# A change to a kernel

A Trainium2 kernel in raw Bass. Each change is traced through the code before it is run; then its result is given, and at the end why.

## The inputs

From the reference program:

~~~python
D_MODEL = 1024
BATCH = 1
SEQ = 256
DEPTH = 2
N_MIXERS = 2
N_META = 16
RWKV_HEAD = 64
RWKV_HEADS = D_MODEL // RWKV_HEAD
DECAY_LORA = max(32, int(round(1.8 * D_MODEL ** 0.5 / 32)) * 32)
AAA_LORA = max(32, int(round(1.8 * D_MODEL ** 0.5 / 32)) * 32)
GATE_LORA = max(32, int(round(0.6 * D_MODEL ** 0.8 / 32)) * 32)
GN_EPS = 64e-5
ATT_HEADS = 16
ATT_KV_HEADS = 4
ATT_HEAD_DIM = D_MODEL // ATT_HEADS
ATT_GROUP = ATT_HEADS // ATT_KV_HEADS
WINDOW = 128
ATT_BLOCK = 128
QKV_WIDTH = (ATT_HEADS + 2 * ATT_KV_HEADS) * ATT_HEAD_DIM
N_BUCKETS = 32
MAX_DISTANCE = 128
N_EXPERTS = 64
TOP_K = 8
N_GROUPS = 8
TOPK_GROUPS = 4
EXPERT_FF = 256
SHARED_FF = 256
ROUTED_SCALE = 2.5
MOE_BLOCK = 256
DEEPNORM_ALPHA = (2 * DEPTH) ** 0.25
DEEPNORM_BETA = (8 * DEPTH) ** -0.25
LN_EPS = 1e-5
N_RWKV_LAYERS = (DEPTH + 1) // 2
N_ATT_LAYERS = DEPTH // 2
kernel_name = 'hybrid_rwkv7_swa_sink_moe_deepnorm'
F32 = jnp.float32
~~~

The reference program's inputs, by name, type and shape:

~~~text
x: float32 [1, 256, 1024]
meta: float32 [16, 1024]
rel_bias: float32 [32, 16]
rwkv_mu: float32 [1, 6, 1024]
rwkv_w0: float32 [1, 1024]
rwkv_w1: float32 [1, 1024, 64]
rwkv_w2: float32 [1, 64, 1024]
rwkv_a0: float32 [1, 1024]
rwkv_a1: float32 [1, 1024, 64]
rwkv_a2: float32 [1, 64, 1024]
rwkv_g1: float32 [1, 1024, 160]
rwkv_g2: float32 [1, 160, 1024]
rwkv_k_k: float32 [1, 1024]
rwkv_k_a: float32 [1, 1024]
rwkv_r_k: float32 [1, 16, 64]
rwkv_w_r: float32 [1, 1024, 1024]
rwkv_w_k: float32 [1, 1024, 1024]
rwkv_w_v: float32 [1, 1024, 1024]
rwkv_w_o: float32 [1, 1024, 1024]
rwkv_lnx_g: float32 [1, 1024]
rwkv_lnx_b: float32 [1, 1024]
attn_w_qkv: float32 [1, 1024, 1536]
attn_b_qkv: float32 [1, 1536]
attn_sinks: float32 [1, 16]
attn_w_o: float32 [1, 1024, 1024]
attn_b_o: float32 [1, 1024]
ln_mix_g: float32 [2, 1024]
ln_mix_b: float32 [2, 1024]
ln_ffn_g: float32 [2, 1024]
ln_ffn_b: float32 [2, 1024]
moe_router: float32 [2, 1024, 64]
moe_bias: float32 [2, 64]
moe_w_gate: float32 [2, 64, 1024, 256]
moe_w_up: float32 [2, 64, 1024, 256]
moe_w_down: float32 [2, 64, 256, 1024]
shared_w_gate: float32 [2, 1024, 256]
shared_w_up: float32 [2, 1024, 256]
shared_w_down: float32 [2, 256, 1024]
~~~

## The kernel

This version passes the check below. Parts that the changes do not touch are left out, as marked.

~~~python
from contextlib import ExitStack
import numpy as np
import concourse.bass as bass
from concourse import mybir
ALU = mybir.AluOpType
ACT = mybir.ActivationFunctionType
AX = mybir.AxisListType
F32 = mybir.dt.float32
I32 = mybir.dt.int32
D = 1024
SEQ = 256
META = 16
T = SEQ + META
P = 128
KC = D // P
TILES = [(0, 128), (128, 128), (256, 16)]
NT = len(TILES)
HEADS = 16
# ... lines 19 to 24 stand in the diff
GLORA = 160
GN_EPS = 64e-5
LN_EPS = 1e-5
EXP_HALF = float(np.exp(-0.5))
ALPHA = float((2 * 2) ** 0.25)
# ... lines 30 to 35 left out
TOPK = 8
# ... lines 37 to 40 left out
SCALE = 2.5
SLOTS = 64
# ... lines 43 to 49 stand in the diff
SLOT = 2048
OUT_OF_RANGE = 65536.0
HIDDEN = -1.0e30
BIASLEN = 2 * T
class Steps:
    def __init__(self, sem, order):
        self.sem, self.first, self.units, n = sem, {}, dict(order), 0
        for name, units in order:
            self.first[name] = n
            n += units
        self.total, self.done = n, 0
    def index(self, name, u=0):
        assert 0 <= u < self.units[name], (name, u)
        return self.first[name] + u
    def at(self, name, u=None):
        return self.sem, self.index(name, self.units[name] - 1 if u is None else u) + 1
    def step(self, name, u=0):
        assert self.index(name, u) == self.done, (name, u, self.index(name, u), self.done)
        self.done += 1
        return self.sem, 1
    def end(self):
        return self.sem, self.total
# ... lines 72 to 82 left out
def hybrid_trunk(nc, I, out):
    with ExitStack() as ctx:
        def sb(name, shape, dt=F32):
            return ctx.enter_context(nc.sbuf_tensor(name, shape, dt))
        def sem(name):
            return ctx.enter_context(nc.semaphore(name))
        ps = ctx.enter_context(nc.psum_tensor("ps", [P, 8, 512], F32))
        ring = sb("ring", [P, RING, SLOT])
        h = sb("h", [P, NT, D])
        lnrow = sb("lnrow", [P, 2, D])
        router = sb("router", [P, 2, KC, E])
        rbias = sb("rbias", [P, 2, E])
        ident = sb("ident", [P, P])
# ... lines 96 to 104 stand in the diff
        up16d = sb("up16d", [P, P])
        low16 = sb("low16", [P, P])
        lowoff = sb("lowoff", [P, P])
        before = sb("before", [P, P])
        notfirst = sb("notfirst", [P, T])
        small = sb("small", [P, 256])
        eps = sb("eps", [P, 2])
# ... lines 112 to 125 left out
        hrows_d = [nc.dram_tensor(f"hrows{l}", (2 * T, D // 2), F32, kind="Internal").ap() for l in range(2)]
# ... lines 127 to 134 left out
        ln_loaded = sem("ln_loaded")
# ... lines 136 to 141 left out
        routed_loaded = [[sem(f"routed_loaded{t}_{j}") for j in range(TOPK // 2)] for t in range(NT - 1)]
        out_stored = sem("out_stored")
# ... lines 144 to 174 left out
        def rw_order(t, who):
# ... lines 176 to 187 left out
                      "dve": [(f"kv_{t}", live)]}[who]
# ... lines 189 to 213 stand in the diff
        moe_dve = [Steps(sem(f"route_dve{l}"),
                         [("zero", 2), ("hT", KC), ("choice", 1), ("top2", 24), ("gs", 1), ("rank", 15), ("keep", 1),
                          ("hide", 1), ("mask", 2), ("top8", 6), ("sel", 2), ("sm", 2), ("g0", 1), ("gsum", 1),
# ... lines 217 to 226 stand in the diff
        def heads_in(k):
# ... lines 228 to 233 left out
        for k in range(len(BATCHES)):
# ... lines 235 to 244 left out
            if k:
# ... lines 246 to 255 stand in the diff
        slot_count = [0] * (3 * SETS)
        slot_free = [None] * (3 * SETS)
        landed = {}
# ... lines 259 to 263 left out
        def slot3(s, k=KC):
            return ring[:, s, :].rearrange("p (k n) -> p k n", k=k)
# ... lines 266 to 294 left out
        plan("rwkv", "g2", s, [(ring[:, s, 0:1024], I["rwkv_g2"][0, 0:P]),
                               (ring[0:GLORA - P, s, 1024:2048], I["rwkv_g2"][0, P:GLORA])], rp.at("g"))
        m_slot, kv_slot = s, (n - 1) % RING
        slot_free[m_slot], slot_free[kv_slot] = rp.at(f"s_{NCH - 2}"), rv.at(f"sp_{NCH - 2}")
# ... lines 299 to 305 stand in the diff
                plan(f"moe{l}", f"sh{j}_{l}", 3 + j, [(ring[:, 3 + j, :], w[l].rearrange("(p k) n -> p (k n)", k=KC))],
                     moe_pe[l].at("sg"))
            plan(f"moe{l}", f"sh2_{l}", 5,
                 [(ring[:, 5, :], I["shared_w_down"][l].rearrange("(p j) n -> p (j n)", j=2))], moe_pe[l].at("sd"))
        class Main:
            onehot, values, index = sem("onehot_made"), sem("values_picked"), sem("index_ready")
# ... lines 312 to 353 left out
        A = [view(2176 * i, KC, T) for i in range(10)]
        kkn, cum = A[0], A[9]
        xx, zT = A[1], A[1]
        rT, kT, vT, wT, aT, gT = A[4], A[5], A[6], A[7], A[8], A[9]
        PEX, PIN, PMX = A[2], A[7], A[3]
        bT, bonus, yT = A[8], A[3], A[1]
# ... lines 360 to 364 left out
        UX = 21760 + 2048
# ... lines 366 to 373 left out
        S = [view(UX + 9 * 512 + 256 + 512 * i, PAIRS, HD) for i in range(2)]
# ... lines 375 to 379 left out
        facc = view(2 * 2176, NT, D)
# ... lines 381 to 389 left out
        few_o = [view(UX, D, rows=META), view(25440, D, rows=META)]
# ... lines 391 to 394 left out
        stat = small[:, 184:184 + 36].rearrange("p (t s) -> p t s", t=NT)
        mv = small[:, 220:226].rearrange("p (t s) -> p t s", t=NT)
        std = small[:, 226:229]
        rstd = small[:, 229:232]
# ... lines 399 to 410 left out
        def psum_of(steps, name, u=0):
            return ps[:, steps.index(name, u) % 8, :]
        def bank_free(eng, steps, evac, name, u=0):
# ... lines 414 to 416 left out
            for nm, first in steps.first.items():
                if first <= i < first + steps.units[nm]:
                    eng.wait_ge(*evac(nm, i - first))
        def r_evac(nm, u):
            base = nm.split("_")[0]
            if base == "ba" and not one_block(int(nm[-1])):
# ... lines 423 to 430 stand in the diff
                return rv.at("bonus", u)
            if nm == "mean":
                return rv.at("ym", u)
# ... lines 434 to 442 stand in the diff
                if nm == "lg":
# ... lines 444 to 476 left out
        macc = view(2176, NT, D)
# ... lines 478 to 516 left out
        rt = [view(17000, TOPK, D), view(5248, TOPK, D)]
        few = view(25192, D)
# ... lines 519 to 535 left out
        aacc = view(20750, NT, D)
# ... lines 537 to 563 left out
        def column(array, e, width=1):
# ... lines 565 to 646 left out
        def pe_expert(pe, L, l, e, this=True):
# ... lines 648 to 677 left out
        def act_expert(act, L, e, this=True):
# ... lines 679 to 706 left out
        def dve_expert(dve, L, e, this=True):
# ... lines 708 to 885 left out
        def _(sp):
# ... lines 887 to 897 left out
            for l in range(2):
# ... lines 899 to 905 left out
                for t in range(NT - 1):
                    for j in range(TOPK // 2):
                        sp.dma_start(rt[t][:, 2 * j:2 * j + 2, :], rv3[P * t:P * t + P, 2 * j:2 * j + 2, :])\
                            .then_inc(routed_loaded[t][j], 16)
# ... lines 910 to 921 stand in the diff
            nc.gpsimd.memset(ident[:, :], 0.0).then_inc(*consts.step("ones", 0))
# ... lines 923 to 935 left out
            def select(m, blk, op, base, cm, pattern, fill=0.0):
                v = m if blk is None else m.rearrange("p (b n) -> p b n", n=blk)
                nc.gpsimd.affine_select(out=v, in_=v, compare_op=op, fill=fill, base=base, pattern=pattern,
                                        channel_multiplier=cm).then_inc(made, 1)
                count[0] += 1
                pool.wait_ge(made, count[0])
# ... lines 942 to 956 left out
            select(lowoff[:, :], HALF, ALU.is_ge, -HALF, 1, [[-HALF, P // HALF], [0, HALF]])
            select(notfirst[:, 0:256], CHUNK, ALU.is_gt, 0, 0, [[0, 256 // CHUNK], [1, CHUNK]])
# ... lines 959 to 966 stand in the diff
            def load_ln(g, b):
                pool.dma_start(lnrow[:, 0, :], row(g)).then_inc(ln_loaded, 16)
                pool.dma_start(lnrow[:, 1, :], row(b)).then_inc(ln_loaded, 16)
            load_ln(I["ln_mix_g"][0], I["ln_mix_b"][0])
            pool.wait_ge(*rv.at("bias"))
# ... lines 972 to 1039 left out
        def _(pe):
            mm_ = nc.tensor.matmul
            def need(name):
                s, v, slot = landed[name]
                pe.wait_ge(s, v)
                return slot
# ... lines 1046 to 1048 left out
            def R(name, u=0):
                return start(rp, r_evac, name, u)
# ... lines 1051 to 1085 left out
            def head_sums(name, src, steps, ready):
                b = R(name)
# ... lines 1088 to 1101 stand in the diff
            for j in range(4):
                b = R("bias", j)
                mm_(b[0:HEADS, 0:T], relt[:, :], onehot[:, j // 2, T * (j % 2):T * (j % 2) + T], start=True,
                    stop=True).then_inc(*rp.step("bias", j))
# ... lines 1106 to 1155 left out
            for t, (r0, n) in enumerate(TILES):
# ... lines 1157 to 1245 left out
                for name, parts in (("m", 1), ("kv", 2)):
                    banks = [R(f"{name}_{t}", j) for j in range(len(live))]
                    for pr in range(PAIRS):
                        for part in range(parts):
                            for j, b in enumerate(banks):
                                rows = slice(CHUNK * j, CHUNK * j + CHUNK)
# ... lines 1252 to 1264 left out
            for c in range(C8):
                pe.wait_ge(*rv.at(f"y_{NCH - 1}"))
                b = R("mean", c)
                mm_(b[:, 0:T], headones[:, :], yT[:, c, :], start=True, stop=True).then_inc(*rp.step("mean", c))
# ... lines 1269 to 1292 stand in the diff
                for k in range(KC):
                    b = start(st, ev, "hT", k)
                    for t, (r0, n) in enumerate(TILES):
# ... lines 1296 to 1321 left out
                for u in range(6):
                    r0, n = TILES[u // 2]
# ... lines 1324 to 1329 left out
                pe.wait_ge(*moe_act[l].end())
# ... lines 1331 to 1333 left out
                pe.wait_ge(few_loaded, 16 * (l + 1))
# ... lines 1335 to 1340 stand in the diff
                return start(ap, a_evac, name, u)
# ... lines 1342 to 1350 left out
            for t in range(NT - 1):
                r0, n = TILES[t]
# ... lines 1353 to 1497 left out
        def _(act):
            A_ = nc.scalar.activation
            def got(name, u=0, st=rp):
                act.wait_ge(*st.at(name, u))
                return psum_of(st, name, u)
# ... lines 1503 to 1518 left out
            for c in range(C8):
                b = got("k", c)[:, 0:T]
                nc.scalar.copy(kT[:, c, :], b)
                nc.scalar.activation(kkn[:, c, :], b, ACT.Copy, scale=param(PKK, c))
                A_(tmpN(c), b, ACT.Square, scale=param(PKK, c)).then_inc(*ra.step("k", c))
# ... lines 1524 to 1530 stand in the diff
                act.wait_ge(*rv.at("cumx", c))
                A_(PMX[:, c, :], PMX[:, c, :], ACT.Exp, scale=-EXP_HALF).then_inc(*ra.step("pm", c))
            for c in range(C8):
                A_(PIN[:, c, :], cum[:, c, :], ACT.Exp, scale=EXP_HALF).then_inc(*ra.step("pi", c))
# ... lines 1535 to 1547 left out
            for t, (r0, n) in enumerate(TILES):
# ... lines 1549 to 1564 left out
                for pair in range(pairs_of(t)):
                    both = (2 * pair, 2 * pair + 1)
# ... lines 1567 to 1593 left out
                    for g in both:
# ... lines 1595 to 1599 left out
                        nc.scalar.copy(bT[hr, prs, cols], by_pair).then_inc(*ra.step(nm))
# ... lines 1601 to 1620 stand in the diff
                for t, (r0, n) in enumerate(TILES):
                    nc.scalar.copy(stage[0:n, t, :].rearrange("p (k m) -> p k m", k=KC),
                                   h[0:n, t, :].rearrange("p (m k) -> p k m", k=KC)).then_inc(staged, 1)
                rows = hrows_d[l].rearrange("(t r) d -> t (r d)", r=2)
# ... lines 1625 to 1628 left out
                for t, (r0, n) in enumerate(TILES):
                    b = got("lg", t, moe_pe[l])
                    A_(score[0:n, t, :], b[0:n, 0:E], ACT.Sigmoid).then_inc(*sa.step("sc", t))
                for j in range(2):
                    b = got("sg", j, moe_pe[l])
                    A_(shid[:, j, :], b[:, 0:T], ACT.Silu).then_inc(*sa.step("sg", j))
                act.wait_ge(*moe_dve[l].end())
# ... lines 1636 to 1642 stand in the diff
            def bias_rows(dst, t, j, keys, plane, heads):
                first = TILES[t][0] - TILES[j][0] - TILES[j][1] + T + keys.start
                act.dma_start(dst, bass.AP(biasd.tensor, plane * BIASLEN + first,
                                           heads + [[1, keys.stop - keys.start]])).then_inc(bias_loaded, 16)
            real, meta = slice(0, P - META), slice(P - META, P)
            for par in range(2):
                heads = [[4 * BIASLEN, PAIRS], [1, META]]
                rows = hank[2][:, par, :]
# ... lines 1651 to 1690 left out
            for k, (t, g) in enumerate(BATCHES):
# ... lines 1692 to 1703 left out
                if t == 2:
                    nc.scalar.copy(turned_of(k)[0:META, 2, :, :], b[0:META, 0:256].rearrange("p (i m) -> p i m", i=2))\
                        .then_inc(*aa.step(f"pt{k}"))
                else:
                    nc.scalar.copy(turned_of(k)[:, t, :, :], b.rearrange("p (i m) -> p i m", i=4))\
                        .then_inc(*aa.step(f"pt{k}"))
# ... lines 1710 to 1726 stand in the diff
            V = nc.vector
            def got(name, u=0, st=rp):
                dve.wait_ge(*st.at(name, u))
                return psum_of(st, name, u)
# ... lines 1731 to 1736 stand in the diff
            def mixes(m):
# ... lines 1738 to 1754 left out
                V.tensor_copy(brow[:, j // 2, T * (j % 2):T * (j % 2) + T], got("bias", j)[0:HEADS, 0:T])\
# ... lines 1756 to 1777 left out
                                       op0=ALU.mult, op1=ALU.mult).then_inc(*rv.step("rk", c))
# ... lines 1779 to 1785 stand in the diff
            for c in range(C8):
                dve.wait_ge(*rv.at("b", c))
                V.scalar_tensor_tensor(out=zT[:, c, :], in0=kkn[:, c, :], scalar=-1.0, in1=PMX[:, c, :],
# ... lines 1789 to 1835 left out
            for t, (r0, n) in enumerate(TILES):
# ... lines 1837 to 1852 left out
                for pair in range(pairs_of(t)):
                    both = (2 * pair, 2 * pair + 1)
# ... lines 1855 to 1896 left out
                for j in range(len(live)):
                    V.tensor_copy(KVS[j], got(f"kv_{t}", j).rearrange("p (c m) -> p c m", c=PAIRS))\
# ... lines 1899 to 1961 stand in the diff
                def fin(ins, name, u=0):
                    ins.then_inc(*st.step(name, u))
                    dve.wait_ge(*st.at(name, u))
                V.memset(score, 0.0).then_inc(*st.step("zero", 0))
# ... lines 1966 to 2033 left out
                for u in range(6):
                    r0, n = TILES[u // 2]
                    cs = slice(512 * (u % 2), 512 * (u % 2) + 512)
# ... lines 2037 to 2043 left out
                es = end_dve[l]
                for half in range(2):
                    dve.wait_ge(*end_pe[l].at("few", half))
                    cs = slice(512 * half, 512 * half + 512)
# ... lines 2048 to 2060 stand in the diff
            for t in range(NT - 1):
                V.tensor_copy(hank[t][:, :, 0], sinks).then_inc(*av.step("sink", t))
# ... lines 2063 to 2100 left out
            for k, (t, g) in enumerate(BATCHES):
# ... lines 2102 to 2116 left out
                V.reciprocal(rden[k % 2][:, 0:heads_in(k)], dens[k % 2][:, 0:heads_in(k)]).then_inc(*av.step(f"den{k}"))
                if k:
                    normalised(k - 1)
# ... lines 2120 to 2155 stand in the diff
        'rwkv_g1', 'rwkv_g2', 'rwkv_k_k', 'rwkv_k_a', 'rwkv_r_k', 'rwkv_w_r', 'rwkv_w_k', 'rwkv_w_v', 'rwkv_w_o',
        'rwkv_lnx_g', 'rwkv_lnx_b', 'attn_w_qkv', 'attn_b_qkv', 'attn_sinks', 'attn_w_o', 'attn_b_o', 'ln_mix_g',
# ... lines 2158 to 2171 left out
    out = nc.dram_tensor("out_0", (1, SEQ, D), _mybir.dt.float32, kind="ExternalOutput").ap()
# ... lines 2173 to 2175 left out
~~~

## The check

Each version is built for the chip and then run in the instruction-level simulator with its race detector on. The run must end, and the outputs must be finite and agree with the reference within bounds. A version can fail by a data race, a semaphore race, a deadlock, NaN or inf, wrong values, a read of memory that it has not written, or a refusal by the build. The simulator fills memory that was never written with NaN and refuses most reads of bytes that still belong to an earlier tile.

## Change 1, to the kernel above

~~~diff
--- before.py
+++ after.py
@@ -19,6 +19,7 @@
 HD = 64
 PAIRS = HEADS // 2
 CHUNK = 32
+QUARTER = T // 4
 HALF = 16
 NCH = -(-T // CHUNK)
 LORA = 64
@@ -43,7 +44,6 @@
 UNROLL = 8
 HEAD = 5
 TAIL = 3
-LN_STEPS = 8
 ARENA = 30400
 SETS = 4
 RING = 6
@@ -96,9 +96,9 @@
         anti = sb("anti", [P, P])
         allones = sb("allones", [P, P])
         headones = sb("headones", [P, P])
-        headcol = sb("headcol", [P, 2 * (KC - 1) + HEADS])
-        headrow = sb("headrow", [HEADS, D])
-        headnorm = sb("headnorm", [HEADS, T])[:, :]
+        headcol = sb("headcol", [P, 2 * (KC - 1) + 2 * HEADS])
+        headrow = sb("headrow", [P, D])
+        headnorm = sb("headnorm", [P, QUARTER])[:, :]
         up16 = sb("up16", [P, P])
         up32 = sb("up32", [P, P])
         up32d = sb("up32d", [P, P])
@@ -189,25 +189,30 @@
             if t == NT - 1 and who != "act":
                 o += state_order(NCH - 1, who)
             return o
+        LN_TILE = (("st0", 1), ("st1", 1), ("mv", 1), ("sub", 1), ("rec", 1), ("out", 1))
+        def ln_steps(t, halves=True):
+            return [(f"{n}_{t}", u) for n, u in (((("res0", 1),) + LN_TILE[0:1] + (("res1", 1),) + LN_TILE[1:])
+                                                 if halves else (("res0", 1),) + LN_TILE)]
         C8 = KC
         rp = Steps(sem("rwkv_pe"), [("xT", C8), ("par", 1), ("wh", 1), ("k", C8), ("bias", 4), ("w", C8),
                                     ("ah", 1), ("n2s", 1), ("a", C8), ("r", C8), ("n2", C8), ("v", C8),
                                     ("bon", C8), ("gh", 2), ("g", C8)]
                    + per_tile(lambda t: rw_order(t, "pe"))
-                   + [("mean", C8), ("vars", 1), ("var", C8), ("o", 9)])
+                   + [("mean", C8), ("vars", 4), ("var", C8), ("o0", 2), ("fw", 1), ("o1_0", 1), ("o1_1", 1)])
         ra = Steps(sem("rwkv_act"), [("xT", C8), ("wh", 1), ("k", C8), ("w", C8), ("ah", 1), ("n2s", 1),
                                      ("a", C8), ("pm", C8), ("pi", C8), ("pp", C8), ("k2t", C8), ("r", C8),
                                      ("v", C8), ("gh", 2), ("g", C8)]
                    + per_tile(lambda t: rw_order(t, "act"))
-                   + [("ysq", C8), ("std", 1), ("few", 4), ("ln", 1)])
+                   + [("ysq", C8), ("std", 1), ("std0", 1), ("fw", 4), ("std2", 1), ("std1", 1)])
         rv = Steps(sem("rwkv_dve"), [("pad", 1)] + [s for c in range(C8) for s in ((f"xx{c}", 1), (f"mix1_{c}", 1))]
                    + [("par", 1), ("omk", 1), ("mix2", C8), ("mix4", C8), ("mix0", C8), ("bias", 4),
                       ("cum", C8), ("cumx", C8), ("mix3", C8), ("rnm", 1), ("rn", 1), ("k2", C8), ("rk", C8),
                       ("mix5", C8), ("kk", C8), ("b", C8), ("z", C8), ("pc", 2), ("bh", C8), ("rh", C8),
                       ("bonus", C8), ("s0", 1)]
                    + per_tile(lambda t: rw_order(t, "dve"))
-                   + [("ym", C8), ("yr", 1), ("yn", C8), ("yb", C8), ("yo", C8), ("res", 9),
-                      ("ln", LN_STEPS)])
+                   + [("ym", C8), ("yr", 1)]
+                   + [(f"{n}{c}", 1) for c in range(C8) for n in ("yn", "yb", "yo")]
+                   + ln_steps(0) + ln_steps(2, False) + ln_steps(1))
         moe_pe = [Steps(sem(f"route_pe{l}"), [("hT", KC), ("lg", NT), ("sg", 4), ("pos", 4), ("sd", 6)])
                   for l in range(2)]
         moe_act = [Steps(sem(f"route_act{l}"), [("sc", NT), ("sg", 2)]) for l in range(2)]
@@ -217,10 +222,14 @@
                           ("grec", 2), ("g1", 1),
                           ("g2", 1), ("kr", 3), ("kr2", 1), ("dest", 3), ("tok", 3), ("pos", 3), ("pos2", 1),
                           ("max", 1), ("maxi", 1), ("sd", 6)]) for l in range(2)]
-        end_act = [Steps(sem(f"combine_act{l}"), [("ln", 1)]) for l in range(2)]
-        end_pe = [Steps(sem(f"combine_pe{l}"), [("few", 2)]) for l in range(2)]
-        end_dve = [Steps(sem(f"combine_dve{l}"), [("few", 2), ("sum", TOPK * (NT - 1)), ("ln", LN_STEPS)])
-                   for l in range(2)]
+        ON_PE, ON_DVE_FIRST, ON_DVE_LAST = (0, 1, 3, 5), (2, 4), (6, 7)
+        NORM = ("st0", "st1", "mv", "sub", "rec", "out")
+        def norm_steps(t):
+            return [(f"{n}_{t}", 1) for n in NORM]
+        end_act = [Steps(sem(f"combine_act{l}"), [("std2", 1), ("std0", 1), ("std1", 1)]) for l in range(2)]
+        end_pe = [Steps(sem(f"combine_pe{l}"), [("few", 2), ("sum0", 2), ("sum1", 2)]) for l in range(2)]
+        end_dve = [Steps(sem(f"combine_dve{l}"), [("few", 2)] + norm_steps(2) + [("sum0", 6)] + norm_steps(0)
+                         + [("sum1", 6)] + norm_steps(1)) for l in range(2)]
         NK = [128, 256, 272]
         BATCHES = [(2, 0)] + [(t, g) for t in (1, 0) for g in range(KV)]
         LAST = len(BATCHES) - 1
@@ -246,10 +255,6 @@
                 ab_pe += [(f"pv{k - 1}", 1)]
                 ab_dve += [(f"nm{k - 1}", 1)]
         ab_pe += [("o1_0", 1), (f"pv{LAST}", 1), ("o1_1", 1), ("oT0", 2), ("fw", 1), ("o0_0", 1), ("o0_1", 1)]
-        LN_TILE = (("st0", 1), ("st1", 1), ("mv", 1), ("sub", 1), ("rec", 1), ("out", 1))
-        def ln_steps(t, halves=True):
-            return [(f"{n}_{t}", u) for n, u in (((("res0", 1),) + LN_TILE[0:1] + (("res1", 1),) + LN_TILE[1:])
-                                                 if halves else (("res0", 1),) + LN_TILE)]
         ab_act += [("oT0", 2), ("std1", 1), ("fw", 4), ("std2", 1), ("std0", 1)]
         ab_dve += [(f"nm{LAST}", 1)] + ln_steps(1) + ln_steps(2, False) + ln_steps(0)
         ap, aa, av = (Steps(sem("attn_pe"), ab_pe), Steps(sem("attn_act"), ab_act), Steps(sem("attn_dve"), ab_dve))
@@ -299,7 +304,7 @@
         n += 2
         for q in range(4):
             plan("rwkv", f"o{q}", n % RING, [(slot3(n % RING), w_nat(I["rwkv_w_o"][0], 256 * q, 256))],
-                 rp.at("o"))
+                 rp.at("o1_0" if q < 2 else "o1_1"))
             n += 1
         def plan_shared(l):
             for j, w in enumerate((I["shared_w_gate"], I["shared_w_up"])):
@@ -423,8 +428,6 @@
                 return rv.at(nm.replace("ba", "off"), u)
             if nm in rv.first and (nm not in ra.first):
                 return rv.at(nm, u)
-            if nm == "n2":
-                return rv.at("kk", u)
             if nm in ("xT", "r", "k", "v", "wh", "w", "ah", "a", "gh", "g", "n2s") or nm.startswith("tr"):
                 return ra.at(nm, u)
             if nm == "bon":
@@ -434,9 +437,15 @@
             if nm == "vars":
                 return ra.at("std")
             if nm == "var":
-                return rv.at("yn", u)
-            if nm == "o":
-                return rv.at("res", u)
+                return rv.at(f"yn{u | 3}")
+            if nm == "n2":
+                return rv.at("kk", u | 3)
+            if nm == "fw":
+                return ra.at("fw")
+            if nm == "o0":
+                return rv.at(f"res{u}_0")
+            if nm in ("o1_0", "o1_1"):
+                return rv.at(f"res{nm[3]}_1")
             return ra.at(nm, u)
         def m_evac(l):
             def f(nm, u):
@@ -910,12 +919,12 @@
                 if l == 0:
                     static("attn")
             o = out[0]
-            sp.wait_ge(*end_dve[1].at("ln", LN_STEPS - 3))
+            sp.wait_ge(*end_dve[1].at("out_2"))
+            sp.dma_start(o[2 * P - META:SEQ, :], h[0:16, 2, :]).then_inc(out_stored, 16)
+            sp.wait_ge(*end_dve[1].at("out_0"))
             sp.dma_start(o[0:P - META, :], h[META:P, 0, :]).then_inc(out_stored, 16)
-            sp.wait_ge(*end_dve[1].at("ln", LN_STEPS - 2))
+            sp.wait_ge(*end_dve[1].at("out_1"))
             sp.dma_start(o[P - META:2 * P - META, :], h[:, 1, :]).then_inc(out_stored, 16)
-            sp.wait_ge(*end_dve[1].at("ln", LN_STEPS - 1))
-            sp.dma_start(o[2 * P - META:SEQ, :], h[0:16, 2, :]).then_inc(out_stored, 16)
             sp.wait_ge(out_stored, 48)
         @block.gpsimd
         def _(pool):
@@ -959,8 +968,10 @@
             select(notfirst[:, 256:T], None, ALU.is_gt, 0, 0, [[1, T - 256]])
             nc.gpsimd.memset(headcol[0:HD, 2 * (KC - 1):2 * (KC - 1) + 1], 1.0)
             nc.gpsimd.memset(headcol[HD:P, 2 * (KC - 1) + 1:2 * (KC - 1) + 2], 1.0)
-            select(headrow[:, :], None, ALU.is_ge, 0, -HD, [[1, D]])
-            select(headrow[:, :], None, ALU.is_ge, HD - 1, HD, [[-1, D]])
+            for j in range(4):
+                rows = headrow[32 * j:32 * j + 32, :]
+                select(rows, None, ALU.is_ge, 0, -HD, [[1, D]])
+                select(rows, None, ALU.is_ge, HD - 1, HD, [[-1, D]])
             select(few_sum, None, ALU.is_ge, 0, 1, [[-TOPK, META]])
             select(few_sum, None, ALU.is_ge, TOPK - 1, -1, [[TOPK, META]])
             pool.nop().then_inc(*consts.step("made"))
@@ -1088,14 +1099,22 @@
                 for c in range(C8):
                     pe.wait_ge(*steps.at(ready, c))
                     first = 2 * (KC - 1 - c)
-                    m = mm_(b[0:HEADS, 0:T], headcol[:, first:first + HEADS], src(c), start=(c == 0),
-                            stop=(c == C8 - 1))
-                m.then_inc(*rp.step(name))
+                    for j in range(4):
+                        m = mm_(b[32 * j:32 * j + 32, 0:QUARTER], headcol[:, first:first + 32],
+                                src(c)[:, QUARTER * j:QUARTER * j + QUARTER], start=(c == 0), stop=(c == C8 - 1),
+                                tile_position=(0, 32 * j))
+                        if c == C8 - 1 and (j == 3 or rp.units[name] == 4):
+                            m.then_inc(*rp.step(name, j if rp.units[name] == 4 else 0))
             def to_channels(name):
-                for c in range(C8):
-                    b = R(name, c)
-                    mm_(b[:, 0:T], headrow[:, P * c:P * c + P], headnorm, start=True, stop=True)\
-                        .then_inc(*rp.step(name, c))
+                for first in (0, 4):
+                    banks = [R(name, first + j) for j in range(4)]
+                    for c in range(4):
+                        for j, b in enumerate(banks):
+                            m = mm_(b[:, QUARTER * c:QUARTER * c + QUARTER],
+                                    headrow[32 * j:32 * j + 32, P * (first + c):P * (first + c) + P],
+                                    headnorm[32 * j:32 * j + 32, :], start=True, stop=True, tile_position=(32 * j, 0))
+                            if c == 3:
+                                m.then_inc(*rp.step(name, first + j))
             lora_in("w", 1, lambda k: rv.at(f"mix1_{k}"))
             proj("k", 2)
             pe.wait_ge(hidden_row, 1)
@@ -1269,24 +1288,28 @@
             head_sums("vars", lambda c: A[0][:, c, :], ra, "ysq")
             pe.wait_ge(*rv.at("yr"))
             to_channels("var")
-            pe.wait_ge(*rv.at("yo"))
-            def out_projection(steps, group, src, slots):
+            def out_weights(half):
+                s = need(f"o{2 * half}")
+                assert need(f"o{2 * half + 1}") == s + 1
+                return ring[:, s:s + 2, :]
+            both = [(R("o0", half), out_weights(half)) for half in range(2)]
+            for c in range(C8):
+                pe.wait_ge(*rv.at(f"yo{c}"))
+                for half, (b, w) in enumerate(both):
+                    m = mm_(b, yT[:, c, 0:P], w[:, :, 256 * c:256 * c + 256], start=(c == 0), stop=(c == C8 - 1))
+                    if c == C8 - 1:
+                        m.then_inc(*rp.step("o0", half))
+            b = R("fw")
+            for c in range(C8):
                 for q in range(4):
-                    s = need(f"{slots}{q}")
-                    for t in range(NT - 1):
-                        r0 = TILES[t][0]
-                        b = group("o", 2 * q + t)
-                        for c in range(C8):
-                            m = mm_(b[:, 0:256], src[:, c, r0:r0 + P], slot3(s)[:, c, :], start=(c == 0),
-                                    stop=(c == C8 - 1))
-                        m.then_inc(*steps.step("o", 2 * q + t))
-                b = group("o", 8)
+                    m = mm_(b[32 * q:32 * q + META, 0:256], yT[:, c, TILES[-1][0]:T],
+                            slot3(landed[f"o{q}"][2])[:, c, :], start=(c == 0), stop=(c == C8 - 1))
+            m.then_inc(*rp.step("fw"))
+            for half in range(2):
+                b, w = R(f"o1_{half}"), out_weights(half)
                 for c in range(C8):
-                    for q in range(4):
-                        m = mm_(b[32 * q:32 * q + META, 0:256], src[:, c, TILES[-1][0]:T],
-                                slot3(landed[f"{slots}{q}"][2])[:, c, :], start=(c == 0), stop=(c == C8 - 1))
-                m.then_inc(*steps.step("o", 8))
-            out_projection(rp, R, yT, "o")
+                    m = mm_(b, yT[:, c, P:2 * P], w[:, :, 256 * c:256 * c + 256], start=(c == 0), stop=(c == C8 - 1))
+                m.then_inc(*rp.step(f"o1_{half}"))
             def moe(l, prev_dve):
                 st, ev = moe_pe[l], m_evac(l)
                 pe.wait_ge(*prev_dve.end())
@@ -1335,6 +1358,14 @@
                 for half in range(2):
                     mm_(ps[0:META, 6 + half, :], few_sum, few[:, 512 * half:512 * half + 512], start=True,
                         stop=True).then_inc(*end_pe[l].step("few", half))
+                for t in range(NT - 1):
+                    for k in ON_PE:
+                        pe.wait_ge(routed_loaded[t][k // 2], 16 * (l + 1))
+                        for half in range(2):
+                            m = mm_(ps[:, 2 * t + half, :], ident[:, :], rt[t][:, k, 512 * half:512 * half + 512],
+                                    start=(k == ON_PE[0]), stop=(k == ON_PE[-1]))
+                            if k == ON_PE[-1]:
+                                m.then_inc(*end_pe[l].step(f"sum{t}", half))
             moe(0, rv)
             pe.wait_ge(*end_dve[0].end())
             def G(name, u=0):
@@ -1524,7 +1555,7 @@
             for c in range(C8):
                 A_(wT[:, c, :], got("w", c)[:, 0:T], ACT.Sigmoid, bias=param(PW0, c)).then_inc(*ra.step("w", c))
             nc.scalar.copy(ahid, got("ah")[0:LORA, 0:T]).then_inc(*ra.step("ah"))
-            A_(headnorm, got("n2s")[0:HEADS, 0:T], ACT.Sqrt).then_inc(*ra.step("n2s"))
+            A_(headnorm, got("n2s")[:, 0:QUARTER], ACT.Sqrt).then_inc(*ra.step("n2s"))
             for c in range(C8):
                 A_(aT[:, c, :], got("a", c)[:, 0:T], ACT.Sigmoid, bias=param(PA0, c)).then_inc(*ra.step("a", c))
             for c in range(C8):
@@ -1601,20 +1632,25 @@
                 for j in range(len(carried(t))):
                     nc.scalar.copy(M[j], got(f"m_{t}", j).rearrange("p (c m) -> p c m", c=PAIRS))\
                         .then_inc(*ra.step(f"m_{t}", j))
+            A_(small[:, 250:251], eps[:, 0:1], ACT.Sqrt)
             for c in range(C8):
                 act.wait_ge(*rv.at("ym", c))
                 A_(A[0][:, c, :], yT[:, c, :], ACT.Square, scale=HD ** -0.5).then_inc(*ra.step("ysq", c))
-            A_(headnorm, got("vars")[0:HEADS, 0:T], ACT.Sqrt, bias=eps[0:HEADS, 1:2]).then_inc(*ra.step("std"))
-            def ln(sa, sv):
-                act.wait_ge(*sv.at("ln", 2))
-                A_(std, mv[:, :, 1], ACT.Sqrt, bias=eps[:, 0:1]).then_inc(*sa.step("ln"))
+            act.wait_ge(*rp.at("vars"))
+            A_(headnorm, psum_of(rp, "vars")[:, 0:QUARTER], ACT.Sqrt, bias=eps[:, 1:2]).then_inc(*ra.step("std"))
+            def deviation(t, sa, sv):
+                n = TILES[t][1]
+                act.wait_ge(*sv.at(f"mv_{t}"))
+                A_(std[0:n, t:t + 1], mv[0:n, t, 1:2], ACT.Sqrt, bias=eps[0:n, 0:1]).then_inc(*sa.step(f"std{t}"))
             def copy_few(st, sa, dst):
-                b = got("o", 8, st)
+                b = got("fw", 0, st)
                 for q in range(4):
                     nc.scalar.copy(dst[:, 256 * q:256 * q + 256], b[32 * q:32 * q + META, 0:256])\
-                        .then_inc(*sa.step("few", q))
+                        .then_inc(*sa.step("fw", q))
+            deviation(0, ra, rv)
             copy_few(rp, ra, few_o[0])
-            ln(ra, rv)
+            deviation(2, ra, rv)
+            deviation(1, ra, rv)
             def moe(l, prev_dve):
                 sa = moe_act[l]
                 act.wait_ge(*prev_dve.end())
@@ -1636,7 +1672,11 @@
                 set_main(l)
                 act_experts(act, main)
                 act_spill(act, l)
-                ln(end_act[l], end_dve[l])
+                for t in (2, 0, 1):
+                    n = TILES[t][1]
+                    act.wait_ge(*end_dve[l].at(f"mv_{t}"))
+                    A_(std[0:n, t:t + 1], mv[0:n, t, 1:2], ACT.Sqrt, bias=eps[0:n, 0:1])\
+                        .then_inc(*end_act[l].step(f"std{t}"))
             moe(0, rv)
             act.wait_ge(*end_dve[0].end())
             act.wait_ge(bias_stored, 16)
@@ -1710,17 +1750,10 @@
             for half in range(2):
                 nc.scalar.copy(oT[:, 4 * half:4 * half + 4, 0:P],
                                got("oT0", half, ap).rearrange("p (c m) -> p c m", c=4)).then_inc(*aa.step("oT0", half))
-            def deviation(t):
-                n = TILES[t][1]
-                act.wait_ge(*av.at(f"mv_{t}"))
-                A_(std[0:n, t:t + 1], mv[0:n, t, 1:2], ACT.Sqrt, bias=eps[0:n, 0:1]).then_inc(*aa.step(f"std{t}"))
-            deviation(1)
-            b = got("fw", 0, ap)
-            for q in range(4):
-                nc.scalar.copy(few_o[1][:, 256 * q:256 * q + 256], b[32 * q:32 * q + META, 0:256])\
-                    .then_inc(*aa.step("fw", q))
-            deviation(2)
-            deviation(0)
+            deviation(1, aa, av)
+            copy_few(ap, aa, few_o[1])
+            deviation(2, aa, av)
+            deviation(0, aa, av)
             moe(1, av)
         @block.vector
         def _(dve):
@@ -1731,6 +1764,12 @@
             V.memset(relt_hidden, HIDDEN).then_inc(hidden_row, 1)
             V.memset(hT[:, :, 0:1], 0.0).then_inc(*rv.step("pad"))
             dve.wait_ge(*rv.at("pad"))
+            def quarters(v):
+                return v.rearrange("p (j n) -> p j n", j=4)
+            def spread(name, c):
+                dve.wait_ge(*rp.at(name, c | 3))
+                first = rp.index(name, c & 4) % 8
+                return ps[:, first:first + 4, QUARTER * (c % 4):QUARTER * (c % 4) + QUARTER]
             def mix(m, k):
                 return V.scalar_tensor_tensor(out=xm[MIXBUF[m]][:, k, :], in0=xx[:, k, :], scalar=mu[:, m, k:k + 1],
                                               in1=hT[:, k, 1:T + 1], op0=ALU.mult, op1=ALU.add)
@@ -1779,7 +1818,8 @@
             dve.wait_ge(*rp.at("r"))
             mixes(5)
             for c in range(C8):
-                V.tensor_tensor(kkn[:, c, :], kkn[:, c, :], got("n2", c)[:, 0:T], ALU.mult).then_inc(*rv.step("kk", c))
+                V.tensor_tensor(quarters(kkn[:, c, :]), quarters(kkn[:, c, :]), spread("n2", c), ALU.mult)\
+                    .then_inc(*rv.step("kk", c))
             dve.wait_ge(*rv.at("kk"))
             for c in range(C8):
                 V.tensor_tensor(bT[:, c, :], kkn[:, c, :], aT[:, c, :], ALU.mult).then_inc(*rv.step("b", c))
@@ -1899,63 +1939,53 @@
                         .then_inc(*rv.step(f"kv_{t}", j))
             state(NCH - 1)
             dve.wait_ge(*rv.at(f"y_{NCH - 1}"))
-            dve.wait_ge(*rp.at("mean"))
             for c in range(C8):
                 V.scalar_tensor_tensor(out=yT[:, c, :], in0=got("mean", c)[:, 0:T], scalar=-1.0 / HD,
                                        in1=yT[:, c, :], op0=ALU.mult, op1=ALU.add).then_inc(*rv.step("ym", c))
             dve.wait_ge(*ra.at("std"))
             V.reciprocal(headnorm, headnorm).then_inc(*rv.step("yr"))
-            for c in range(C8):
-                V.tensor_tensor(yT[:, c, :], yT[:, c, :], got("var", c)[:, 0:T], ALU.mult).then_inc(*rv.step("yn", c))
             dve.wait_ge(bonus_shifted, KC)
             for c in range(C8):
-                dve.wait_ge(*rv.at("yn", c))
+                V.tensor_tensor(quarters(yT[:, c, :]), quarters(yT[:, c, :]), spread("var", c), ALU.mult)\
+                    .then_inc(*rv.step(f"yn{c}"))
+                dve.wait_ge(*rv.at(f"yn{c}"))
                 V.scalar_tensor_tensor(out=yT[:, c, :], in0=yT[:, c, :], scalar=param(PLG, c), in1=bonus[:, c, :],
-                                       op0=ALU.mult, op1=ALU.add).then_inc(*rv.step("yb", c))
-            for c in range(C8):
-                dve.wait_ge(*rv.at("yb", c))
-                V.tensor_tensor(yT[:, c, :], yT[:, c, :], gT[:, c, :], ALU.mult).then_inc(*rv.step("yo", c))
-            dve.wait_ge(*rv.at("yo"))
+                                       op0=ALU.mult, op1=ALU.add).then_inc(*rv.step(f"yb{c}"))
+                dve.wait_ge(*rv.at(f"yb{c}"))
+                V.tensor_tensor(yT[:, c, :], yT[:, c, :], gT[:, c, :], ALU.mult).then_inc(*rv.step(f"yo{c}"))
+            def normalise(sv, sa, acc, t, add):
+                n = TILES[t][1]
+                for half in range(2):
+                    if t < NT - 1 or not half:
+                        add(half, slice(512 * half, 512 * half + 512) if t < NT - 1 else slice(0, D))\
+                            .then_inc(*sv.step(f"res{half}_{t}"))
+                        dve.wait_ge(*sv.at(f"res{half}_{t}"))
+                    V.bn_stats(stat[0:n, t, 6 * half:6 * half + 6], acc[:, 512 * half:512 * half + 512])\
+                        .then_inc(*sv.step(f"st{half}_{t}"))
+                dve.wait_ge(*sv.at(f"st1_{t}"))
+                V.bn_aggr(mv[0:n, t, :], stat[0:n, t, :]).then_inc(*sv.step(f"mv_{t}"))
+                dve.wait_ge(*sv.at(f"mv_{t}"))
+                V.scalar_tensor_tensor(out=acc, in0=acc, scalar=mv[0:n, t, 0:1], in1=lnrow[0:n, 0, :],
+                                       op0=ALU.subtract, op1=ALU.mult).then_inc(*sv.step(f"sub_{t}"))
+                dve.wait_ge(*sa.at(f"std{t}"))
+                V.reciprocal(rstd[0:n, t:t + 1], std[0:n, t:t + 1]).then_inc(*sv.step(f"rec_{t}"))
+                dve.wait_ge(*sv.at(f"rec_{t}"))
+                V.scalar_tensor_tensor(out=h[0:n, t, :], in0=acc, scalar=rstd[0:n, t:t + 1], in1=lnrow[0:n, 1, :],
+                                       op0=ALU.mult, op1=ALU.add).then_inc(*sv.step(f"out_{t}"))
             dve.wait_ge(h_loaded, 64)
-            def residual(steps, st, sa, few_o, acc):
-                for q in range(4):
-                    for t in range(NT - 1):
-                        b = got("o", 2 * q + t, st)
-                        V.scalar_tensor_tensor(out=acc[:, t, 256 * q:256 * q + 256],
-                                               in0=h[:, t, 256 * q:256 * q + 256], scalar=ALPHA,
-                                               in1=b[:, 0:256], op0=ALU.mult, op1=ALU.add)\
-                            .then_inc(*steps.step("res", 2 * q + t))
-                dve.wait_ge(*sa.at("few"))
-                V.scalar_tensor_tensor(out=acc[0:META, NT - 1, :], in0=h[0:META, NT - 1, :], scalar=ALPHA, in1=few_o,
-                                       op0=ALU.mult, op1=ALU.add).then_inc(*steps.step("res", 8))
-            def ln(steps, sa, acc, which):
-                for t, (r0, n) in enumerate(TILES):
-                    for j in range(2):
-                        m = V.bn_stats(stat[0:n, t, 6 * j:6 * j + 6], acc[0:n, t, 512 * j:512 * j + 512])
-                m.then_inc(*steps.step("ln", 0))
-                dve.wait_ge(*steps.at("ln", 0))
-                V.memset(mv, 1.0).then_inc(*steps.step("ln", 1))
-                dve.wait_ge(*steps.at("ln", 1))
-                for t, (r0, n) in enumerate(TILES):
-                    m = V.bn_aggr(mv[0:n, t, :], stat[0:n, t, :])
-                m.then_inc(*steps.step("ln", 2))
-                dve.wait_ge(*steps.at("ln", 2))
-                dve.wait_ge(ln_loaded, 32 * which)
-                for t, (r0, n) in enumerate(TILES):
-                    m = V.scalar_tensor_tensor(out=acc[0:n, t, :], in0=acc[0:n, t, :], scalar=mv[0:n, t, 0:1],
-                                               in1=lnrow[0:n, 0, :], op0=ALU.subtract, op1=ALU.mult)
-                m.then_inc(*steps.step("ln", 3))
-                dve.wait_ge(*sa.at("ln"))
-                V.reciprocal(rstd, std).then_inc(*steps.step("ln", 4))
-                dve.wait_ge(*steps.at("ln", 4))
-                for t, (r0, n) in enumerate(TILES):
-                    V.scalar_tensor_tensor(out=h[0:n, t, :], in0=acc[0:n, t, :], scalar=rstd[0:n, t:t + 1],
-                                           in1=lnrow[0:n, 1, :], op0=ALU.mult, op1=ALU.add)\
-                        .then_inc(*steps.step("ln", 5 + t))
-                dve.wait_ge(*steps.at("ln"))
-            residual(rv, rp, ra, few_o[0], facc)
-            dve.wait_ge(*rv.at("res"))
-            ln(rv, ra, facc, 1)
+            dve.wait_ge(ln_loaded, 32)
+            for t in (0, 2, 1):
+                n = TILES[t][1]
+                def add(half, cs):
+                    if t == NT - 1:
+                        dve.wait_ge(*ra.at("fw"))
+                        projected = few_o[0]
+                    else:
+                        projected = got("o0", half) if t == 0 else got(f"o1_{half}")
+                    return V.scalar_tensor_tensor(out=facc[0:n, t, cs], in0=h[0:n, t, cs], scalar=ALPHA, in1=projected,
+                                                  op0=ALU.mult, op1=ALU.add)
+                normalise(rv, ra, facc[0:n, t, :], t, add)
+            dve.wait_ge(*rv.end())
             def moe(l):
                 st = moe_dve[l]
                 sp_ = moe_pe[l]
@@ -2048,13 +2078,48 @@
                     V.tensor_tensor(macc[0:META, NT - 1, cs], macc[0:META, NT - 1, cs], ps[0:META, 6 + half, :],
                                     ALU.add).then_inc(*es.step("few", half))
                 dve.wait_ge(*es.at("few"))
+                dve.wait_ge(ln_loaded, 32 * (2 + 2 * l))
+                def norm_tile(t):
+                    n = TILES[t][1]
+                    acc = macc[0:n, t, :]
+                    for half in range(2):
+                        V.bn_stats(stat[0:n, t, 6 * half:6 * half + 6], acc[:, 512 * half:512 * half + 512])\
+                            .then_inc(*es.step(f"st{half}_{t}"))
+                    dve.wait_ge(*es.at(f"st1_{t}"))
+                    V.bn_aggr(mv[0:n, t, :], stat[0:n, t, :]).then_inc(*es.step(f"mv_{t}"))
+                    dve.wait_ge(*es.at(f"mv_{t}"))
+                    V.scalar_tensor_tensor(out=acc, in0=acc, scalar=mv[0:n, t, 0:1], in1=lnrow[0:n, 0, :],
+                                           op0=ALU.subtract, op1=ALU.mult).then_inc(*es.step(f"sub_{t}"))
+                    dve.wait_ge(*end_act[l].at(f"std{t}"))
+                    V.reciprocal(rstd[0:n, t:t + 1], std[0:n, t:t + 1]).then_inc(*es.step(f"rec_{t}"))
+                    dve.wait_ge(*es.at(f"rec_{t}"))
+                    V.scalar_tensor_tensor(out=h[0:n, t, :], in0=acc, scalar=rstd[0:n, t:t + 1], in1=lnrow[0:n, 1, :],
+                                           op0=ALU.mult, op1=ALU.add).then_inc(*es.step(f"out_{t}"))
+                norm_tile(NT - 1)
                 for t in range(NT - 1):
-                    for k in range(TOPK):
+                    acc = macc[:, t, :]
+                    u = 0
+                    def add(k):
                         dve.wait_ge(routed_loaded[t][k // 2], 16 * (l + 1))
-                        V.tensor_tensor(macc[:, t, :], macc[:, t, :], rt[t][:, k, :], ALU.add)\
-                            .then_inc(*es.step("sum", TOPK * t + k))
-                        dve.wait_ge(*es.at("sum", TOPK * t + k))
-                ln(es, end_act[l], macc, 2 + 2 * l)
+                        if u:
+                            dve.wait_ge(*es.at(f"sum{t}", u - 1))
+                        V.tensor_tensor(acc, acc, rt[t][:, k, :], ALU.add).then_inc(*es.step(f"sum{t}", u))
+                    for k in ON_DVE_FIRST:
+                        add(k)
+                        u += 1
+                    dve.wait_ge(*es.at(f"sum{t}", u - 1))
+                    for half in range(2):
+                        dve.wait_ge(*end_pe[l].at(f"sum{t}", half))
+                        cs = slice(512 * half, 512 * half + 512)
+                        V.tensor_tensor(acc[:, cs], acc[:, cs], ps[:, 2 * t + half, :], ALU.add)\
+                            .then_inc(*es.step(f"sum{t}", u))
+                        u += 1
+                    for k in ON_DVE_LAST:
+                        add(k)
+                        u += 1
+                    dve.wait_ge(*es.at(f"sum{t}"))
+                    norm_tile(t)
+                dve.wait_ge(*es.end())
             moe(0)
             dve.wait_ge(attn_loaded, 16 * 4)
             V.tensor_scalar(bq8, bqkv, 0.125, None, ALU.mult).then_inc(*av.step("bq"))
@@ -2120,36 +2185,16 @@
             normalised(LAST)
             dve.wait_ge(attn_base, NT)
             dve.wait_ge(ln_loaded, 32 * 3)
-            def norm_tile(t, projected):
+            for t in (1, 2, 0):
                 n = TILES[t][1]
-                acc = aacc[0:n, t, :]
-                for half in range(2):
-                    cs = slice(512 * half, 512 * half + 512)
-                    name = f"res{half}_{t}"
+                def add(half, cs):
                     if t == NT - 1:
-                        if not half:
-                            V.tensor_tensor(acc, acc, projected(0), ALU.add).then_inc(*av.step(name))
-                            dve.wait_ge(*av.at(name))
+                        dve.wait_ge(*aa.at("fw"))
+                        projected = few_o[1]
                     else:
-                        V.tensor_tensor(acc[:, cs], acc[:, cs], projected(half), ALU.add).then_inc(*av.step(name))
-                        dve.wait_ge(*av.at(name))
-                    V.bn_stats(stat[0:n, t, 6 * half:6 * half + 6], acc[:, cs]).then_inc(*av.step(f"st{half}_{t}"))
-                dve.wait_ge(*av.at(f"st1_{t}"))
-                V.bn_aggr(mv[0:n, t, :], stat[0:n, t, :]).then_inc(*av.step(f"mv_{t}"))
-                dve.wait_ge(*av.at(f"mv_{t}"))
-                V.scalar_tensor_tensor(out=acc, in0=acc, scalar=mv[0:n, t, 0:1], in1=lnrow[0:n, 0, :],
-                                       op0=ALU.subtract, op1=ALU.mult).then_inc(*av.step(f"sub_{t}"))
-                dve.wait_ge(*aa.at(f"std{t}"))
-                V.reciprocal(rstd[0:n, t:t + 1], std[0:n, t:t + 1]).then_inc(*av.step(f"rec_{t}"))
-                dve.wait_ge(*av.at(f"rec_{t}"))
-                V.scalar_tensor_tensor(out=h[0:n, t, :], in0=acc, scalar=rstd[0:n, t:t + 1], in1=lnrow[0:n, 1, :],
-                                       op0=ALU.mult, op1=ALU.add).then_inc(*av.step(f"out_{t}"))
-            def few_projected(half):
-                dve.wait_ge(*aa.at("fw"))
-                return few_o[1]
-            norm_tile(1, lambda half: got(f"o1_{half}", 0, ap))
-            norm_tile(NT - 1, few_projected)
-            norm_tile(0, lambda half: got(f"o0_{half}", 0, ap))
+                        projected = got(f"o{t}_{half}", 0, ap)
+                    return V.tensor_tensor(aacc[0:n, t, cs], aacc[0:n, t, cs], projected, ALU.add)
+                normalise(av, aa, aacc[0:n, t, :], t, add)
             dve.wait_ge(*av.end())
             moe(1)
 _INS = ['x', 'meta', 'rel_bias', 'rwkv_mu', 'rwkv_w0', 'rwkv_w1', 'rwkv_w2', 'rwkv_a0', 'rwkv_a1', 'rwkv_a2',
~~~

### Trace

1. Hunks in order.
- Constants: `QUARTER = 68`; `LN_STEPS` removed.
- SBUF: `headcol` [128,46], `headrow` [128,1024], `headnorm` [128,68].
- Step lists: `rp` gets `vars` 4, `o0`, `fw`, `o1_*`; `ra` gets `std0/fw/std2/std1`; `rv` gets per-chunk `yn/yb/yo` and per-tile norm steps; `end_*` gets sums and norms.
- Ring release: `o{q}` slots freed at `o1_0`/`o1_1`.
- `r_evac`: rules for `n2`, `var`, `fw`, `o0`, `o1_*`.
- SP: output stores in tile order 2, 0, 1.
- Pool: `headrow` selects per quadrant.
- PE: tiled `head_sums` and `to_channels`, new output projection, `ident` sums into banks 0..3.
- ACT: quarter-shaped square roots, a dummy Sqrt into `small[:, 250:251]`, `deviation` per tile.
- DVE: `spread`, the merged yn/yb/yo loop, shared `normalise`, split expert sum.

2. Space: `headcol` grows 64 bytes per partition, `headnorm` shrinks 816, `headrow` keeps 4096. No growth.

3. `headcol`. For chunk c, `first = 14 - 2c`. The ones in columns 14 and 15 fall at output rows 2c and 2c+1. At c=0 the slice is 14:46, the exact width; at c=7 it is 0:32, with the ones at rows 14 and 15. Rows 16..31 receive zero sums. The zero fill of the wider array is in unprinted lines.

4. `head_sums` writes `b[32j:32j+32, 0:68]` from tokens 68j..68j+67, with 4*68 = 272 = T. Do the four groups in one bank clear each other with `start`? The Trainium skill's PSUM page limits the cleared zero region on trn2 to the bank times the written quadrants, and each group owns one quadrant. Closed. Increments: `n2s` has one unit, on j=3; `vars` has four, `step(name, j)` for j=0..3 in order. ACT waits for the last and reads unit 0's bank, where `R(name)` wrote.

5. Rows 16..31 of each `headnorm` quadrant hold zero for `n2s` and sqrt(eps) for `vars`. Can a reciprocal of zero make inf, then inf*0? The `vars` path adds `eps[:, 1:2]`. For `n2s`, `rnm` precedes `rn`, but its lines are left out. The name and the order suggest a clamp before the reciprocal; this stays a small residue. The fill of `eps` over all rows is also unprinted.

6. `headrow` select on rows 32j..32j+31 keeps n - 64p >= 0 and 63 + 64p - n >= 0. For p=0 this keeps 0..63, for p=15 it keeps 960..1023, and for p=16 n>=1024 never holds, so zeros. The padded rows contribute nothing if finite. Start partitions 0, 32, 64, 96 match the row tiles.

7. `to_channels`: bank j gets token quarter j, column block c gets channel block first+c. The outputs of different row tiles go to four different banks, as the PSUM page requires. `spread` reads `ps[:, first:first+4, 68*(c%4)...]`: bank = quarter, block = channel, the same layout. It waits for `c | 3`, the last bank's increment, which is on the c==3 matmul. The [128,4,68] operand matches `quarters(...)`, and it is the only PSUM input.

8. Does `first:first+4` stay inside eight banks? For `n2`: 8+1+1+8+4+8+1+1+8+8 = 48, bank 0; chunk 4 gives bank 4. For `var`: 82 + X + 8 + 4, where X is the unprinted `rw_order` total. X must be 2 mod 4. The padding of `vars` to four units while only unit 0's bank is used fits an alignment, but the printed lines do not fix X.

9. Bank reuse, counting from mean = 0: vars 8..11, var 12..19, o0 20..21, fw 22, o1_0 23, o1_1 24. Taking the wait as the step eight earlier: var0 needs `ym4`; var4..7 need `vars`, hence `std`; o0, fw and o1_0 need var0..3, hence `yn3`, the last reader of those four banks; o1_1 needs var4, hence `yn7`. The old wait on yn{u} would be too early, but `u | 3` covers it. `v` after `n2` waits for `kk` at `u | 3`, also right. ACT reading `fw` sits in bank 6 relative to mean, while yn4..7 read banks 0..3 relative. No collision.

10. Merged DVE loop: yn, wait, yb, wait, yo; in-place writes are ordered. Removing the whole `mean` wait leaves `got("mean", c)` before the write of `yT[:, c]`, and mean matmul c reads only that chunk. PE waits `yo{c}` before reading chunk c.

11. Projection: `ring[:, s:s+2, :]` sliced at 256c:256c+256 gives [128,2,256], 512 columns in one bank, q=2*half then 2*half+1. Adjacent slots are asserted. Slots q<2 are last read by `o1_0`, after `o0` and `fw`; q>=2 by `o1_1`. `fw` reads `landed` slots already waited for by the `both` list. The new slot release is right.

12. `normalise` order: res0, st0, res1, st1, mv, sub, rec, out for t=0 and 1; tile 2 skips res1. `rv` lists 0, 2, 1 and the loop is (0, 2, 1). ACT: std0, fw four units, std2, std1, matching `ra`. Cycle? DVE tile 0 needs o0 and std0; ACT std0 needs mv_0; tile 2 needs fw, which PE issues without needing DVE past yo7; tile 1 needs o1. No cycle. Attention uses (1, 2, 0), and ACT does 1, fw, 2, 0. `facc` tile 2 (6400..7423) overlaps `bonus` from 6528, but all yb steps have been waited for.

13. The removed `V.memset(mv, 1.0)`: does any unwritten row feed the square root? `deviation` takes `[0:n]` and the reciprocal takes `[0:n]`, so only aggregated rows are read. Closed.

14. Combine. PE k=0,1,3,5, DVE 2,4, then 6,7: all eight once. `ident` as lhsT gives the rows unchanged. PE waits `routed_loaded[t][k // 2]` before each read. Banks 2t+half = 0..3; few uses 6 and 7. Are banks 0..3 drained? PE first waits `few_loaded`, a load of rows the experts produced; its chain is unprinted, but expert results must leave PSUM before such rows exist, and DVE takes `sd` before the experts. The increments come at k=5, half 0 then half 1. DVE adds bank 2t after half 0 while PE may write bank 2t+1, a different bank.

15. DVE sum units for tile 0: k=2 is 0, k=4 waits 0 and is 1, then a wait; halves are 2 and 3 on disjoint columns; k=6 waits 3; k=7 waits 4; total 6, as listed. `u` is read by the closure at call time. Norm order 2, 0, 1 matches `end_dve` and `end_act`. DVE no longer waits for j=0, but PE does and DVE waits for PE, so the second layer's increment stays ordered behind.

16. SP waits `out_2`, `out_0`, `out_1`, each after the tile's write to `h`; `lnrow` waits stay 64 and 128. The dummy Sqrt's column 250 lies beyond `rstd` (231); other users of `small` above 231 are unprinted. Unprinted lines naming an old step (`ln`, `res`, `yo`) would stop the build; none is visible.

17. Weighing: no certain fault on printed lines. The riskiest new access is `spread` over four banks, closed by `dve.wait_ge(*rp.at(name, c | 3))` and the `u | 3` evacuations, with alignment of `var` the remaining uncertainty. The forecast is a pass.

Verdict before the run: it passes the check (chance of passing: 87 in 100).

### Result

The version passed the check. It also gave the right result on a Trainium2 chip.

## Why change 1 passed

A near version failed with a data race:

~~~text
PsumBankConflict: PSUM bank conflict (core 0): PE WRITE(ps) and the earlier PE WRITE(ps) both use PSUM bank 0, partitions 0-31, and nothing orders them: the earlier instruction is PE instruction #222 and engine PE is only synchronized with PE instructions through #165. PSUM collision: two Tensor Engine matmuls from different row tiles (stationary operands at SBUF partitions 0 and 32, tiling mode 32x128) write the same PSUM bank quadrant (partitions 0-127 and 0-127) without ordering. The PE array runs different row tiles of one tiling mode concurrently; on trn2 this is NRT error 1004 (PSUM_COLLISION) at 4 or more fp32 columns per matmul and silently wrong sums at 1-2 columns.
[cut]
~~~

From that version to this one (the hunks that bear on the fault; 2 others are left out):

~~~diff
--- before.py
+++ after.py
@@ -199,5 +199,5 @@
                                     ("bon", C8), ("gh", 2), ("g", C8)]
                    + per_tile(lambda t: rw_order(t, "pe"))
-                   + [("mean", C8), ("vars", 1), ("var", C8), ("o0", 2), ("fw", 1), ("o1_0", 1), ("o1_1", 1)])
+                   + [("mean", C8), ("vars", 4), ("var", C8), ("o0", 2), ("fw", 1), ("o1_0", 1), ("o1_1", 1)])
         ra = Steps(sem("rwkv_act"), [("xT", C8), ("wh", 1), ("k", C8), ("w", C8), ("ah", 1), ("n2s", 1),
                                      ("a", C8), ("pm", C8), ("pi", C8), ("pp", C8), ("k2t", C8), ("r", C8),
@@ -440,5 +438,7 @@
                 return ra.at("std")
             if nm == "var":
-                return rv.at(f"yn{u}")
+                return rv.at(f"yn{u | 3}")
+            if nm == "n2":
+                return rv.at("kk", u | 3)
             if nm == "fw":
                 return ra.at("fw")
@@ -1104,12 +1104,16 @@
                                 src(c)[:, QUARTER * j:QUARTER * j + QUARTER], start=(c == 0), stop=(c == C8 - 1),
                                 tile_position=(0, 32 * j))
-                m.then_inc(*rp.step(name))
+                        if c == C8 - 1 and (j == 3 or rp.units[name] == 4):
+                            m.then_inc(*rp.step(name, j if rp.units[name] == 4 else 0))
             def to_channels(name):
-                for c in range(C8):
-                    b = R(name, c)
-                    for j in range(4):
-                        m = mm_(b[:, QUARTER * j:QUARTER * j + QUARTER], headrow[32 * j:32 * j + 32, P * c:P * c + P],
-                                headnorm[32 * j:32 * j + 32, :], start=True, stop=True, tile_position=(32 * j, 0))
-                    m.then_inc(*rp.step(name, c))
+                for first in (0, 4):
+                    banks = [R(name, first + j) for j in range(4)]
+                    for c in range(4):
+                        for j, b in enumerate(banks):
+                            m = mm_(b[:, QUARTER * c:QUARTER * c + QUARTER],
+                                    headrow[32 * j:32 * j + 32, P * (first + c):P * (first + c) + P],
+                                    headnorm[32 * j:32 * j + 32, :], start=True, stop=True, tile_position=(32 * j, 0))
+                            if c == 3:
+                                m.then_inc(*rp.step(name, first + j))
             lora_in("w", 1, lambda k: rv.at(f"mix1_{k}"))
             proj("k", 2)
@@ -1760,4 +1765,10 @@
             V.memset(hT[:, :, 0:1], 0.0).then_inc(*rv.step("pad"))
             dve.wait_ge(*rv.at("pad"))
+            def quarters(v):
+                return v.rearrange("p (j n) -> p j n", j=4)
+            def spread(name, c):
+                dve.wait_ge(*rp.at(name, c | 3))
+                first = rp.index(name, c & 4) % 8
+                return ps[:, first:first + 4, QUARTER * (c % 4):QUARTER * (c % 4) + QUARTER]
             def mix(m, k):
                 return V.scalar_tensor_tensor(out=xm[MIXBUF[m]][:, k, :], in0=xx[:, k, :], scalar=mu[:, m, k:k + 1],
@@ -1808,5 +1819,6 @@
             mixes(5)
             for c in range(C8):
-                V.tensor_tensor(kkn[:, c, :], kkn[:, c, :], got("n2", c)[:, 0:T], ALU.mult).then_inc(*rv.step("kk", c))
+                V.tensor_tensor(quarters(kkn[:, c, :]), quarters(kkn[:, c, :]), spread("n2", c), ALU.mult)\
+                    .then_inc(*rv.step("kk", c))
             dve.wait_ge(*rv.at("kk"))
             for c in range(C8):
@@ -1935,5 +1947,6 @@
             dve.wait_ge(bonus_shifted, KC)
             for c in range(C8):
-                V.tensor_tensor(yT[:, c, :], yT[:, c, :], got("var", c)[:, 0:T], ALU.mult).then_inc(*rv.step(f"yn{c}"))
+                V.tensor_tensor(quarters(yT[:, c, :]), quarters(yT[:, c, :]), spread("var", c), ALU.mult)\
+                    .then_inc(*rv.step(f"yn{c}"))
                 dve.wait_ge(*rv.at(f"yn{c}"))
                 V.scalar_tensor_tensor(out=yT[:, c, :], in0=yT[:, c, :], scalar=param(PLG, c), in1=bonus[:, c, :],
~~~

The riskiest place is `to_channels`. It splits the K=128 array into four row tiles with `tile_position=(32 * j, 0)`, and row tiles may run at the same time. The rule, given by the message and by the Trainium skill's PSUM page, is that different row tiles of one tiling mode must not write one bank quadrant unordered.

The passing code takes `banks = [R(name, first + j) for j in range(4)]` and loops `for j, b in enumerate(banks)`, so row tile j writes only its own bank. Channel blocks share that bank as column ranges, all from one row tile.

The near version took one `b = R(name, c)` and wrote all four j into it. Its message names stationary operands at partitions 0 and 32 in bank 0. That is likely j=0 and j=1 of `n2`, chunk 0, since `n2` starts at index 48, which is bank 0.

The other edits follow from the new layout. `spread` gathers the quarters from four banks after `rp.at(name, c | 3)`. The `u | 3` evacuations hold a bank until its last reading channel is done. `("vars", 4)` moves `var` by three steps, so `first:first + 4` can start at bank 0 or 4. `head_sums` keeps one bank because its column tiles write separate quadrants from one row group.

The trace in hindsight. The forecast was right. Step 7 decided it: row tiles go to four different banks. Step 17 instead names the `spread` wait as the closing line. That wait guards the reader, while the bank choice in `to_channels` prevents this collision.

Recounted: `n2` at 48; `var` at 94 + X, so X must be 2 mod 4; `o1_1` at 24 relative to `mean`, needing `yn7`; six sum units per tile.

Step 3 (zero fill), step 5 (clamp, `eps` rows), step 8 (X), step 14 (banks drained before the `ident` sums) and step 16 (other users of `small`, old step names) rested on left-out lines. The passing simulator run settles these for the check, and the correct chip result supports them for the tested inputs.

To carry over. When a matmul is split into row tiles, check that tiles of one tiling mode which may run together write different PSUM banks, or different quadrants of one bank. Then recheck the bank alignment, the reader's wait and the evacuation wait for the group of banks.
